# A change to a kernel

A Trainium2 kernel in Tile for eight cores. Each change is traced through the code before it is run; then its result is given, and at the end why.

## The inputs

From the reference program:

~~~python
D_MODEL = 2048
BATCH = 1
SEQ = 256
DEPTH = 2
N_META = 16
GRID_W = 64
GLA_HEADS = 4
GLA_DK = 128
GLA_DV = 256
GLA_RANK = 16
GLA_TAU = 16.0
GLA_CHUNK = 64
NA_HEADS = 16
NA_DH = 64
NA_WIN_H = 8
NA_WIN_W = 16
NA_QB = 16
NA_KB = 32
D_FF = 4 * D_MODEL
DEEPNORM_ALPHA = (2 * DEPTH) ** 0.25
DEEPNORM_BETA = (8 * DEPTH) ** -0.25
LN_EPS = 1e-5
MIX_WIDTH = GLA_HEADS * GLA_DV + NA_HEADS * NA_DH
PROJ_SIZES = (GLA_HEADS * GLA_DK, GLA_HEADS * GLA_DK, GLA_HEADS * GLA_DV, GLA_HEADS * GLA_DV,
              2 * GLA_RANK, NA_HEADS * NA_DH, NA_HEADS * NA_DH, NA_HEADS * NA_DH)
kernel_name = "hybrid_gla_natten_deepnorm_encoder"
_drawn_inputs = setup_float32
def setup_float32(seed: int = 0) -> dict:
    key = jax.random.key(0)
    ks = jax.random.split(key, 14)
    nrm = jax.random.normal
    f32 = jnp.float32
    p_total = sum(PROJ_SIZES)
    return {
        "x": nrm(ks[0], (BATCH, SEQ, D_MODEL), f32),
        "meta": nrm(ks[1], (N_META, D_MODEL), f32),
        "w_in": nrm(ks[2], (DEPTH, D_MODEL, p_total), f32) * D_MODEL ** -0.5,
        "gla_w_up": nrm(ks[3], (DEPTH, 2, GLA_RANK, GLA_HEADS * GLA_DK), f32) * GLA_RANK ** -0.5,
        "gla_b_up": 0.1 * nrm(ks[4], (DEPTH, 2, GLA_HEADS * GLA_DK), f32),
        "gla_norm_w": 1.0 + 0.02 * nrm(ks[5], (DEPTH, GLA_DV), f32),
        "na_rel_bias": 0.1 * nrm(ks[6], (DEPTH, NA_HEADS, 2 * NA_WIN_H - 1, 2 * NA_WIN_W - 1), f32),
        "w_out": nrm(ks[7], (DEPTH, MIX_WIDTH, D_MODEL), f32) * (MIX_WIDTH ** -0.5 * DEEPNORM_BETA),
        "ln1_w": 1.0 + 0.02 * nrm(ks[8], (DEPTH, D_MODEL), f32),
        "ln1_b": 0.02 * nrm(ks[9], (DEPTH, D_MODEL), f32),
        "w_ff1": nrm(ks[10], (DEPTH, D_MODEL, D_FF), f32) * D_MODEL ** -0.5,
        "w_ff2": nrm(ks[11], (DEPTH, D_FF, D_MODEL), f32) * (D_FF ** -0.5 * DEEPNORM_BETA),
        "ln2_w": 1.0 + 0.02 * nrm(ks[12], (DEPTH, D_MODEL), f32),
        "ln2_b": 0.02 * nrm(ks[13], (DEPTH, D_MODEL), f32),
    }
def setup_float32(seed=0):
    import zlib
    import numpy as np
    out = dict(_drawn_inputs(seed))
    spreads = {}
    factors = {'gla_b_up': 6.293, 'gla_norm_w': 8.0, 'na_rel_bias': 8.0}
    for name, (base, spread) in spreads.items():
        noise = np.random.default_rng([zlib.crc32(name.encode()), seed]).standard_normal(out[name].shape)
        drawn = base * np.exp(spread * noise) if base else spread * noise
        out[name] = __import__('jax').numpy.asarray(drawn.astype(out[name].dtype))
    for name, factor in factors.items():
        out[name] = (out[name] * factor).astype(out[name].dtype)
    return out
def setup_inputs():
    return {k: jnp.asarray(v).astype(jnp.bfloat16) for k, v in setup_float32(0).items()}
~~~

## The kernel

This version passes the check below. Parts that the changes do not touch are left out, as marked.

~~~python
from concourse import mybir, bass
AX = ("core_a", "core_b", "hbm")
NC8 = 8
T = 272
TP = 274
NM = 16
D = 2048
KT = 16
DEPTH = 2
ALPHA = (2 * DEPTH) ** 0.25
EPS = 1e-5
NEG = -30000.0
LEVELS = [32, 64, 128, 256]
def input_shard_spec():
    return {
        "gla_w_up": (None, None, None, ("core_a", "core_b")),
        "gla_b_up": (None, None, ("core_a", "core_b")),
        "gla_norm_w": (None, "hbm"),
        "na_rel_bias": (None, AX, None, None),
        "w_out": (None, None, AX),
        "w_ff1": (None, None, AX),
        "w_ff2": (None, AX, None),
    }
def mk(ap, off, dims):
    return bass.AP(ap.tensor, ap.offset + off, [list(ap.ap[0])] + [list(d) for d in dims])
def kernel(tc, ins, outs):
    nc = tc.nc
    bf = mybir.dt.bfloat16
    f32 = mybir.dt.float32
    u16 = mybir.dt.uint16
    ACT = mybir.ActivationFunctionType
    OP = mybir.AluOpType
    AXX = mybir.AxisListType.X
    G = [list(range(NC8))]
    V, S, P, PE, SY = nc.vector, nc.scalar, nc.gpsimd, nc.tensor, nc.sync
    out = outs[0]
    with (
# ... lines 38 to 45 left out
        tc.tile_pool(name="dr", bufs=1, space=bass.MemoryType.DRAM) as drp,
    ):
# ... lines 48 to 54 left out
        prow = cp.tile([32, 128], bf, name="prow")
        lrow = cp.tile([128, 128], bf, name="lrow")
        wup = cp.tile([32, DEPTH, 2, 128], bf, name="wup")
        V.memset(prow[:], 0.0)
        V.memset(wup[:], 0.0)
        LN = ("ln1_w", "ln1_b", "ln2_w", "ln2_b")
        for i, n in enumerate(LN):
            S.dma_start(out=lrow[32 * i:32 * i + 32, :], in_=ins[n][:, :].rearrange("l (f p) -> (l f) p", p=128))
        S.dma_start(out=prow[16:18, :], in_=ins["gla_norm_w"][:, :])
        S.dma_start(out=prow[18:22, :], in_=ins["gla_b_up"][:, :, :].rearrange("l z p -> (l z) p"))
        for z in range(2):
            S.dma_start(out=wup[16 * z:16 * z + 16, :, z, :], in_=ins["gla_w_up"][:, z].rearrange("l r p -> r l p"))
        stage_x = ap.tile([128, 2, 8, T], bf, name="stage_x", tag="stage")
        xtok = stage_x[:].rearrange("p a b c -> p (a b c)")[:, 0:4096].rearrange("p (a d) -> p a d", a=2)
        mtok = wp.tile([16, D], bf, name="mtok", tag="s3")
        SY.dma_start(out=xtok[:, 0, :], in_=ins["x"][0, 0:128, :])
        SY.dma_start(out=xtok[:, 1, :], in_=ins["x"][0, 128:256, :])
        SY.dma_start(out=mtok[:], in_=ins["meta"][:, :])
        NCOL = 928
        SEG = {"lr": 0, "gq": 32, "gk": 160, "gv": 288, "nq": 416, "nk": 544, "nv": 672, "gr": 800}
        def gate(dma, inst):
            if inst is not None:
                tc.add_manual_dep(dma.ins, inst.ins.name, mybir.DependencyInfo(mybir.DependencyClass.Sync, mybir.DependencyReason.DATA), reason="pace")
        def chunks_win(l, slot_tag, halves):
            wt = wp.tile([128, KT, NCOL], bf, name=f"win{l}", tag=slot_tag)
            wsrc = ins["w_in"][l].rearrange("(kt p) c -> p kt c", p=128)
            col = {
                "lr": 3072, "gq": hd128, "gk": hd128 + 512, "gv": pid128 + 1024, "gr": pid128 + 2048,
                "nq": pid128 + 3104, "nk": pid128 + 4128, "nv": pid128 + 5152,
            }
            win[l] = wt
            todo = []
            for n in ORDER:
                w = 32 if n == "lr" else 128
                c = col[n]
                nh = 1 if n == "lr" else halves
                st = KT // nh
                for h in range(nh):
                    ks = slice(h * st, h * st + st)
                    src = wsrc[:, ks, c:c + w] if isinstance(c, int) else wsrc[:, ks, bass.ds(c, w)]
                    todo.append((wt[:, ks, SEG[n]:SEG[n] + w], src))
            return todo
        def chunks_wout(l):
            wt = wp.tile([128, KT, 256], bf, name=f"wout{l}", tag=f"wout{l}")
            wout[l] = wt
            src = ins["w_out"][l].rearrange("(kt p) c -> p kt c", p=128)
            return [(wt[:, k:k + 8, :], src[:, k:k + 8, :]) for k in range(0, KT, 8)]
        def chunks_ff1(l, tag):
            wt = wp.tile([128, KT, 1024], bf, name=f"ff1{l}", tag=tag)
            wff1[l] = wt
            src = ins["w_ff1"][l].rearrange("(kt p) c -> p kt c", p=128)
            return [(wt[:, k:k + 8, c:c + 256], src[:, k:k + 8, c:c + 256]) for c in range(0, 1024, 256) for k in (0, 8)]
        def chunks_ff2(l, tag):
            wt = wp.tile([128, 8, 2048], bf, name=f"ff2{l}", tag=tag)
            wff2[l] = wt
            src = ins["w_ff2"][l].rearrange("(kt p) c -> p kt c", p=128)
            return [(wt[:, k:k + 1, :], src[:, k:k + 1, :]) for k in range(8)]
        def pump(todo, n, inst=None):
            for _ in range(min(n, len(todo))):
                o, i = todo.pop(0)
                d = SY.dma_start(out=o, in_=i)
                gate(d, inst)
        win = [None, None]
        wout = [None, None]
        wff1 = [None, None]
        wff2 = [None, None]
        ORDER = ("lr", "gq", "gk", "nq", "nk", "gv", "nv", "gr")
        q_win0 = chunks_win(0, "s1", 1)
        pump(q_win0, 99)
        ident = cp.tile([128, 128], bf, name="ident")
        P.memset(ident[:], 1.0)
        P.affine_select(out=ident[:], in_=ident[:], pattern=[[1, 128]], compare_op=OP.is_equal, fill=0.0, base=0, channel_multiplier=-1)
        ones_b = cp.tile([128, 1], bf, name="ones_b")
        V.memset(ones_b[:], 1.0)
        lnc = cp.tile([8, 128], f32, name="lnc")
        V.memset(lnc[:], 1.0 / D)
        lnm = cp.tile([8, 128], f32, name="lnm")
        V.memset(lnm[:], -1.0 / D)
        epsc = cp.tile([128, 1], f32, name="epsc")
        V.memset(epsc[:], EPS)
        blk = ap.tile([8, 4, 128], f32, name="blk", tag="asb")
        P.memset(blk[:], 1.0 / 256)
        P.affine_select(out=blk[:], in_=blk[:], pattern=[[-2, 4], [0, 128]], compare_op=OP.is_ge, fill=0.0, base=0, channel_multiplier=1)
        P.affine_select(out=blk[:], in_=blk[:], pattern=[[2, 4], [0, 128]], compare_op=OP.is_ge, fill=0.0, base=1, channel_multiplier=-1)
        pairm = cp.tile([8, 128], f32, name="pairm")
        mdiag = cp.tile([128, 4, 128], bf, name="mdiag")
        P.memset(mdiag[:], 1.0)
        for i in range(4):
            v = mdiag[:, i, :].rearrange("p (b u) -> p b u", u=16)
            P.affine_select(out=v, in_=v, pattern=[[-16, 8], [0, 16]], compare_op=OP.is_ge, fill=0.0, base=0, channel_multiplier=1)
            P.affine_select(out=v, in_=v, pattern=[[16, 8], [0, 16]], compare_op=OP.is_ge, fill=0.0, base=15, channel_multiplier=-1)
            sg = 1 if i % 2 == 0 else -1
            P.affine_select(out=mdiag[:, i, :], in_=mdiag[:, i, :], pattern=[[sg, 128]], compare_op=OP.is_ge, fill=0.0, base=0, channel_multiplier=-sg)
        rsb = wp.tile([64, 28, 128], bf, name="rsb", tag="s2")
        V.memset(rsb[:], NEG)
        rb = ins["na_rel_bias"]
        for l in range(DEPTH):
            for h in range(2):
                src = rb[l, h, 4:11, :].partition_broadcast(64)
                P.dma_start(out=rsb[:, (2 * l + h) * 7:(2 * l + h) * 7 + 7, 48:79], in_=src)
        scr = drp.tile([64, 3584], bf, name="scr")
        P.dma_start(out=scr[:], in_=rsb[:].rearrange("c a b -> c (a b)"))
        bt = cp.tile([128, 4, 6, 64], bf, name="bt")
        for half in range(2):
            for lh in range(4):
                base = scr[:]
                src = bass.AP(base.tensor, base.offset + lh * 896 + (1 - half) * 128 + 63, [[3583, 64], [128, 6], [1, 64]])
                P.dma_start(out=bt[64 * half:64 * half + 64, lh, :, :], in_=src)
        wmask = cp.tile([128, 64], bf, name="wmask")
        P.memset(wmask[:], 0.0)
        for half in range(2):
            pr = slice(64 * half, 64 * half + 64)
            P.affine_select(out=wmask[pr, 0:48], in_=wmask[pr, 0:48], pattern=[[1, 48]], compare_op=OP.is_ge, fill=NEG, base=8, channel_multiplier=-1)
            P.affine_select(out=wmask[pr, 16:64], in_=wmask[pr, 16:64], pattern=[[-1, 48]], compare_op=OP.is_ge, fill=NEG, base=7 - 16, channel_multiplier=1)
        btv = bt[:].rearrange("p a b c -> p (a b) c")
        P.tensor_tensor(out=btv, in0=btv, in1=mk(wmask[:], 0, [[0, 24], [1, 64]]), op=OP.add)
        k0 = cp.tile([128, 2, T], bf, name="k0")
        q0 = cp.tile([128, 2, T], bf, name="q0")
        P.memset(k0[:], 0.0)
        P.memset(q0[:], 0.0)
        td = cp.tile([128, 4, 128], bf, name="td")
        tt = cp.tile([16, 2, 16], bf, name="tt")
        P.memset(td[:], 0.0)
        P.memset(tt[:], 0.0)
        C = cp.tile([128, 2 * (T + 1)], f32, name="C")
        V.memset(C[:], 0.0)
        ga = cp.tile([128, 5, 2, 17], f32, name="ga")
        V.memset(ga[:], 0.0)
        onesT = cp.tile([128, 1], f32, name="onesT")
        V.memset(onesT[:], 1.0)
        V.tensor_copy(pairm[:], blk[:, bass.ds(hd, 1), :].rearrange("p a b -> p (a b)"))
        def lncol(which, l, j):
            return pown[:, 2 * which + l, j:j + 1]
        hT = ap.tile([128, KT, TP], bf, name="hT")
        ex = ap.tile([128, 16, T], bf, name="ex", tag="ex")
        hown = ap.tile([128, 2, T], f32, name="hown")
        for g in range(0, KT, 3):
            n = min(3, KT - g)
            pt = pa.tile([128, 3, T], bf, name="pt", tag="pa")
# ... lines 194 to 202 left out
        pp = pa.tile([128, 32], bf, name="pp", tag="pa")
        PE.transpose(pp[:], prow[:], ident[0:32, 0:32])
        pcol = cp.tile([128, 32], f32, name="pcol")
        V.tensor_copy(pcol[:], pp[:])
        pl = pa.tile([128, 128], bf, name="pl", tag="pa")
        PE.transpose(pl[:], lrow[:], ident[:])
        wcol = cp.tile([128, 128], bf, name="wcol")
        V.tensor_copy(wcol[:], pl[:])
        pown = cp.tile([128, 8, 2], f32, name="pown")
        V.tensor_copy(pown[:], wcol[:].rearrange("p (a f) -> p a f", f=16)[:, :, bass.ds(pid2, 2)])
        id2 = cp.tile([2, 2], f32, name="id2")
        V.tensor_copy(id2[:], ident[0:2, 0:2])
        V.tensor_copy(hown[:], hT[:, bass.ds(pid2, 2), 0:T])
        q_out0 = chunks_wout(0)
        pump(q_out0, 99)
        q_ff10 = chunks_ff1(0, "s2")
        pump(q_ff10, 99)
        def allgather(dst, src, pattern="R p f -> S p R f"):
            with tc.collective(replica_groups=G, shared_outs=[dst], sems=1) as cc:
                (recv,) = cc.sems
                inc = cc.remote_dma_broadcast_einops(dst, src, remote_sem=recv, repeat=pattern)
                cc.wait_inc(recv, inc, acquire=[dst])
        def alltoall(dst, src):
            with tc.collective(replica_groups=G, shared_outs=[dst], sems=1) as cc:
                (recv,) = cc.sems
                inc = cc.remote_dma_broadcast_einops(dst, src, remote_sem=recv, rearrange="R p S f -> S p R f")
                cc.wait_inc(recv, inc, acquire=[dst])
        st_rx = ap.tile([8, 2, T], f32, name="st_rx")
        ss_rx = ap.tile([8, T], f32, name="ss_rx")
        def layernorm(z, which, l, lo):
            n = T - lo
            zb = t1.tile([128, 2, T], bf, name="zb", tag="zb")
            sq = t1.tile([128, 2, T], bf, name="sq", tag="sq")
            V.tensor_copy(zb[:, :, lo:], z[:, :, lo:])
            S.activation(out=sq[:, :, lo:], in_=z[:, :, lo:], func=ACT.Square)
            st = ap.tile([1, 2, T], f32, name="st", tag="lg")
            for i, src in enumerate((zb, sq)):
                ps = pa.tile([128, 512], f32, name="ps_st", tag="pa")
                for j in range(2):
                    PE.matmul(ps[0:1, 0:n], lhsT=ones_b[:], rhs=src[:, j, lo:], start=(j == 0), stop=(j == 1))
                V.tensor_copy(st[:, i, lo:], ps[0:1, 0:n])
            allgather(st_rx[:, :, lo:], st[:, :, lo:], "R p a f -> S (R p) a f")
            mu = pa.tile([128, 512], f32, name="mu", tag="pa")
            e2 = pa.tile([128, 512], f32, name="e2", tag="pa")
            PE.matmul(mu[:, 0:n], lhsT=lnc[:], rhs=st_rx[:, 0, lo:], start=True, stop=True)
            PE.matmul(e2[:, 0:n], lhsT=lnc[:], rhs=st_rx[:, 1, lo:], start=True, stop=True)
            msq = t1.tile([128, T], f32, name="msq", tag="rm")
            rstd = t1.tile([128, T], f32, name="rstd", tag="rstd")
            S.activation(out=msq[:, 0:n], in_=mu[:, 0:n], func=ACT.Square)
            V.scalar_tensor_tensor(out=rstd[:, 0:n], in0=e2[:, 0:n], scalar=EPS, in1=msq[:, 0:n], op0=OP.add, op1=OP.subtract)
            V.tensor_scalar(out=rstd[:, 0:n], in0=rstd[:, 0:n], scalar1=EPS, scalar2=None, op0=OP.max)
            S.activation(out=rstd[:, 0:n], in_=rstd[:, 0:n], func=ACT.Ln)
            S.activation(out=rstd[:, 0:n], in_=rstd[:, 0:n], func=ACT.Exp, scale=-0.5)
            zc = ap.tile([128, 2, T], f32, name="zc", tag="xg")
            for j in range(2):
                V.tensor_tensor(out=zc[:, j, 0:n], in0=z[:, j, lo:], in1=mu[:, 0:n], op=OP.subtract)
                V.tensor_tensor(out=zc[:, j, 0:n], in0=zc[:, j, 0:n], in1=rstd[:, 0:n], op=OP.mult)
                V.tensor_scalar(out=hown[:, j, lo:], in0=zc[:, j, 0:n], scalar1=lncol(2 * which, l, j), scalar2=lncol(2 * which + 1, l, j), op0=OP.mult, op1=OP.add)
            hb = t1.tile([128, 2, T], bf, name="hb", tag="zb")
            S.copy(hb[:, :, lo:], hown[:, :, lo:])
            dst8 = mk(hT[:], lo, [[2 * TP, 8], [TP, 2], [1, n]])
            allgather(dst8, hb[:, :, lo:], "R p j f -> S p R j f")
        negmu = ap.tile([128, T], f32, name="negmu")
        rstd_ = ap.tile([128, T], f32, name="rstd_")
        lnv = ap.tile([128, T], f32, name="lnv")
        def ln_send(z, j, which, l, lo):
            n = T - lo
            zw = tp.tile([128, T], bf, name="zw")
            S.activation(out=zw[:, 0:n], in_=z[:, j, lo:], func=ACT.Copy, scale=lncol(2 * which, l, j))
            allgather(mk(hT[:], j * TP + lo, [[2 * TP, 8], [1, n]]), zw[:, 0:n])
            if j == 0:
                stt["zb"] = t1.tile([128, 2, T], bf, name="zb", tag="zb")
                stt["sq"] = t1.tile([128, 2, T], bf, name="sq", tag="sq")
            V.tensor_copy(stt["zb"][:, j, lo:], z[:, j, lo:])
            S.activation(out=stt["sq"][:, j, lo:], in_=z[:, j, lo:], func=ACT.Square)
        stt = {}
        def ln_stats(z, which, l, lo, rows):
            n = T - lo
            st = ap.tile([1, 2, T], f32, name="st", tag="lg")
            for i, src in enumerate((stt["zb"], stt["sq"])):
                ps = pa.tile([128, 512], f32, name="ps_st", tag="pa")
                for j in range(2):
                    PE.matmul(ps[0:1, 0:n], lhsT=ones_b[:], rhs=src[:, j, lo:], start=(j == 0), stop=(j == 1))
                V.tensor_copy(st[:, i, lo:], ps[0:1, 0:n])
            allgather(st_rx[:, :, lo:], st[:, :, lo:], "R p a f -> S (R p) a f")
            mu = pa.tile([128, 512], f32, name="mu", tag="pa")
            e2 = pa.tile([128, 512], f32, name="e2", tag="pa")
            PE.matmul(mu[:, 0:n], lhsT=lnm[:], rhs=st_rx[:, 0, lo:], start=True, stop=True)
            PE.matmul(e2[:, 0:n], lhsT=lnc[:], rhs=st_rx[:, 1, lo:], start=True, stop=True)
            S.copy(negmu[:, lo:], mu[:, 0:n])
            msq = t1.tile([128, T], f32, name="msq", tag="rm")
            S.activation(out=msq[:, lo:], in_=mu[:, 0:n], func=ACT.Square)
            V.scalar_tensor_tensor(out=lnv[:, lo:], in0=e2[:, 0:n], scalar=EPS, in1=msq[:, lo:], op0=OP.add, op1=OP.subtract)
            V.tensor_scalar(out=lnv[:, lo:], in0=lnv[:, lo:], scalar1=EPS, scalar2=None, op0=OP.max)
            S.activation(out=lnv[:, lo:], in_=lnv[:, lo:], func=ACT.Ln)
            S.activation(out=rstd_[:, lo:], in_=lnv[:, lo:], func=ACT.Exp, scale=-0.5)
            mr = None
            if rows:
                sd = t1.tile([2, T], f32, name="sd", tag="rm")
                mr = cp.tile([2, T], bf, name="mr")
                S.activation(out=sd[:], in_=lnv[0:2, :], func=ACT.Exp, scale=0.5)
                V.tensor_scalar(out=sd[:], in0=sd[:], scalar1=id2[:, 1:2], scalar2=None, op0=OP.mult)
                V.scalar_tensor_tensor(out=mr[:], in0=negmu[0:2, :], scalar=id2[:, 0:1], in1=sd[:], op0=OP.mult, op1=OP.add)
            for j in range(2):
                P.tensor_tensor(out=hown[:, j, lo:], in0=z[:, j, lo:], in1=negmu[:, lo:], op=OP.add)
                P.tensor_tensor(out=hown[:, j, lo:], in0=hown[:, j, lo:], in1=rstd_[:, lo:], op=OP.mult)
                P.tensor_scalar(out=hown[:, j, lo:], in0=hown[:, j, lo:], scalar1=lncol(2 * which, l, j), scalar2=lncol(2 * which + 1, l, j), op0=OP.mult, op1=OP.add)
            return mr
        def set_wb(which, l):
            for i in range(2):
                c = (2 * which + i) * 32 + 16 * l
                V.tensor_copy(hT[:, :, T + i], wcol[:, c:c + 16])
        for l in range(DEPTH):
            last = l == DEPTH - 1
            lo = NM if last else 0
            nt = T - lo
            W = win[l]
            q_rest = []
            def proj(name, w=128):
                ps = pm.tile([128, 512], f32, name="ps_proj", tag="pm")
                for k in range(KT):
                    mm = PE.matmul(ps[0:w, 0:T], lhsT=W[:, k, SEG[name]:SEG[name] + w], rhs=hT[:, k, 0:T], start=(k == 0), stop=(l == 0 and k == KT - 1))
                    if l == 1 and k % 8 == 0:
                        if name == "lr" and k == 0:
                            pump(q_pre, 99, mm)
                            q_rest.extend(chunks_wout(1))
                            q_rest.extend(chunks_ff1(1, "s2"))
                        elif name not in ("gr",):
                            pump(q_rest, 1, mm)
                if l == 1:
                    PE.matmul(ps[0:w, 0:T], lhsT=cdr[:, SEG[name]:SEG[name] + w], rhs=mr[:], start=False, stop=True)
                return ps
            def evac(dst, ps, scale=1.0, w=128):
                if l == 0:
                    S.activation(out=dst, in_=ps[0:w, 0:T], func=ACT.Copy, scale=scale)
                elif scale == 1.0:
                    V.tensor_tensor(out=dst, in0=ps[0:w, 0:T], in1=rstd_[0:w, :], op=OP.mult)
                else:
                    V.scalar_tensor_tensor(out=dst, in0=ps[0:w, 0:T], scalar=scale, in1=rstd_[0:w, :], op0=OP.mult, op1=OP.mult)
            ps_lr = proj("lr", 32)
            lr = tp.tile([32, T], bf, name="lr")
            evac(lr[:], ps_lr, w=32)
            xg = ap.tile([128, 2, T], f32, name="xg", tag="xg")
            lg = ap.tile([128, 2, T], f32, name="lg", tag="lg")
            for z in range(2):
                psg = pa.tile([128, 512], f32, name="psg", tag="pa")
                PE.matmul(psg[:, 0:T], lhsT=wup[:, l, z, :], rhs=lr[:], start=True, stop=True)
                i = 18 + 2 * l + z
                V.tensor_scalar(out=xg[:, z, :], in0=psg[:, 0:T], scalar1=pcol[:, i:i + 1], scalar2=-159.0, op0=OP.add, op1=OP.max)
# ... lines 352 to 358 left out
            q2 = ap.tile([128, 2, T], bf, name="q2", tag="q2")
# ... lines 360 to 362 left out
            kk = ap.tile([128, T], bf, name="kk")
            evac(kk[:], ps_k)
            Ca = C[:]
            dg = tp.tile([128, 2, T], f32, name="arg", tag="arg")
            V.tensor_tensor(out=mk(dg[:], 0, [[T, 2], [16, 17], [1, 16]]), in0=mk(Ca, 1, [[T, 2], [16, 17], [1, 16]]), in1=mk(Ca, 8, [[273, 2], [16, 17], [0, 16]]), op=OP.subtract)
            E = ap.tile([128, 4, T], bf, name="E")
# ... lines 369 to 375 left out
            gx = tp.tile([128, 5, 2, 17], f32, name="gx")
            S.activation(out=gx[:], in_=ga[:], func=ACT.Abs)
            gb = tp.tile([128, 5, 2, 17], bf, name="gb")
            S.activation(out=gb[:], in_=gx[:], func=ACT.Exp, scale=-1.0 / 16)
            qd = ap.tile([128, 2, T], bf, name="qd")
            kd = ap.tile([128, 2, T], bf, name="kd")
            V.tensor_tensor(out=qd[:], in0=E[:, 0:2, :], in1=q2[:], op=OP.mult)
            V.tensor_tensor(out=kd[:], in0=E[:, 2:4, :], in1=mk(kk[:], 0, [[0, 2], [1, T]]), op=OP.mult)
            kt_ = ap.tile([128, 4, 2, T], bf, name="kt_", tag="u")
            qt_ = ap.tile([128, 4, 2, T], bf, name="qt_", tag="z")
            for li, SS in enumerate(LEVELS):
                H, nb, p16 = SS // 2, 256 // SS, SS // 16
                hb = p16 // 2
                for z in range(2):
                    for dst, src, late in (((kt_, kd, z == 1), (qt_, qd, z == 0)) if li else ((k0, kd, z == 1), (q0, qd, z == 0))):
                        o = H if late else 0
                        dd = [[SS, nb], [16, hb], [1, 16]]
                        V.tensor_tensor(out=mk(dst[:], (2 * max(li - 1, 0) + z) * T + o, dd), in0=mk(src[:], z * T + o, dd), in1=mk(gb[:], (2 * li + z) * 17 + (hb if late else 0), [[p16, nb], [1, hb], [0, 16]]), op=OP.mult)
            for z in range(2):
                for dst, src, late in ((kt_, kd, z == 1), (qt_, qd, z == 0)):
                    o, nb = (256, 1) if late else (0, 16)
                    dd = [[16, nb], [1, 16]]
                    V.tensor_tensor(out=mk(dst[:], (6 + z) * T + o, dd), in0=mk(src[:], z * T + o, dd), in1=mk(gb[:], (8 + z) * 17 + o // 16, [[1, nb], [0, 16]]), op=OP.mult)
            ps_nq = proj("nq")
            nq = ap.tile([128, T], bf, name="nq")
            evac(nq[:], ps_nq, 0.125)
            ps_nk = proj("nk")
            nk = ap.tile([128, T], bf, name="nk")
            evac(nk[:], ps_nk)
            npt = []
            for hh in range(2):
                pr = slice(64 * hh, 64 * hh + 64)
                ps4 = []
                for qt in range(2):
                    sp = pn.tile([128, 512], f32, name="sp", tag="pn")
                    PE.matmul(sp[:, 0:T], lhsT=nq[pr, 16 + 128 * qt:144 + 128 * qt], rhs=nk[pr, :], start=True, stop=False)
                    bsl = bt[:, 2 * l + hh, 2 - 2 * qt:6 - 2 * qt, :].rearrange("p a b -> p (a b)")
                    PE.matmul(sp[:, 16:T], lhsT=ident[:], rhs=bsl, start=False, stop=True)
                    nmx = tp.tile([128, 1], f32, name="nmx")
                    V.tensor_reduce(out=nmx[:], in_=sp[:, 0:T], axis=AXX, op=OP.max, negate=True)
                    pe_ = tp.tile([128, T], bf, name="pe_")
                    sm = tp.tile([128, 1], f32, name="sm")
# ... lines 418 to 421 left out
                if not last:
                    sp = pn.tile([128, 512], f32, name="sp", tag="pn")
                    PE.matmul(sp[0:16, 0:16], lhsT=nq[pr, 0:16], rhs=nk[pr, 0:16], start=True, stop=True)
                    nmx = tp.tile([128, 1], f32, name="nmx")
                    V.tensor_reduce(out=nmx[0:16], in_=sp[0:16, 0:16], axis=AXX, op=OP.max, negate=True)
                    pem = tp.tile([16, 16], bf, name="pem")
                    sm = tp.tile([128, 1], f32, name="sm")
# ... lines 429 to 431 left out
                pT = pn.tile([128, 3, T], bf, name="pT", tag="pn")
                for qt in range(2):
                    for i, (c0, cn) in enumerate(((16, 128), (144, 128), (0, 16))):
                        PE.transpose(pT[0:cn, i, 16 + 128 * qt:144 + 128 * qt], ps4[qt][:, c0:c0 + cn], ident[:])
                if not last:
                    PE.transpose(pT[0:16, 2, 0:16], pem[:], ident[0:16, 0:16])
                pts = tp.tile([128, 3, T], bf, name="pts")
                V.tensor_copy(pts[:, 0:2, 16:], pT[:, 0:2, 16:])
                S.copy(pts[0:16, 2, lo:], pT[0:16, 2, lo:])
                npt.append(pts)
            ps_v = proj("gv")
            vT = tp.tile([128, T], bf, name="vT")
            evac(vT[:], ps_v)
            pv = pa.tile([128, 3, 128], bf, name="pv", tag="pa")
            PE.transpose(pv[:, 0, :], vT[:, 0:128], ident[:])
            PE.transpose(pv[:, 1, :], vT[:, 128:256], ident[:])
            PE.transpose(pv[0:16, 2, :], vT[:, 256:272], ident[:])
            gvt = ap.tile([128, 3, 128], bf, name="gvt")
            V.tensor_copy(gvt[:, 0:2, :], pv[:, 0:2, :])
            V.tensor_copy(gvt[0:16, 2, :], pv[0:16, 2, :])
            ps_nv = proj("nv")
            nvT = tp.tile([128, T], bf, name="vT")
            evac(nvT[:], ps_nv)
            pv = pa.tile([128, 3, 128], bf, name="pv", tag="pa")
            PE.transpose(pv[:, 0, :], nvT[:, 16:144], ident[:])
            PE.transpose(pv[:, 1, :], nvT[:, 144:272], ident[:])
            PE.transpose(pv[0:16, 2, :], nvT[:, 0:16], ident[:])
            nvt = ap.tile([128, 3, 128], bf, name="nvt")
            V.tensor_copy(nvt[:, 0:2, :], pv[:, 0:2, :])
            V.tensor_copy(nvt[0:16, 2, :], pv[0:16, 2, :])
            ps_r = proj("gr")
            rm = t1.tile([128, T], f32, name="rm", tag="rm")
            rw = ap.tile([128, T], f32, name="rw")
            sr = ap.tile([128, T], f32, name="sr")
            rr = sr
            evac(rr[:], ps_r)
            V.tensor_scalar(out=rm[:], in0=rr[:], scalar1=-80.0, scalar2=None, op0=OP.max)
            S.activation(out=rw[:], in_=rr[:], func=ACT.Copy, scale=pcol[:, 16 + l:17 + l])
            S.activation(out=rm[:], in_=rm[:], func=ACT.Exp, scale=-1.0)
            S.activation(out=rm[:], in_=rm[:], func=ACT.Ln, bias=1.0)
            S.activation(out=rm[:], in_=rm[:], func=ACT.Exp, scale=-1.0)
            V.tensor_tensor(out=sr[:], in0=rw[:], in1=rm[:], op=OP.mult)
            FB = pa.tile([128, 4, 128], f32, name="FB", tag="pa")
            for s in range(2):
                for z in range(2):
                    PE.matmul(FB[:, 2 * s + z, :], lhsT=kd[:, z, 128 * s:128 * s + 128], rhs=qd[:, z, 128 * s:128 * s + 128], start=True, stop=True)
            V.copy_predicated(td[:], mdiag[:].bitcast(u16), FB[:])
            A = [pa.tile([128, 512], f32, name=f"A{i}", tag="pa") for i in range(3)]
            for s in range(2):
                o = 128 * s
                for z in range(2):
                    K_, Q_ = kt_[:, 1, z], qt_[:, 1, z]
                    ko, qo = (0, 64) if z == 0 else (64, 0)
                    PE.matmul(A[s][ko:ko + 64, o + qo:o + qo + 64], lhsT=K_[:, o + ko:o + ko + 64], rhs=Q_[:, o + qo:o + qo + 64], start=True, stop=True)
                    K_, Q_ = kt_[:, 0, z], qt_[:, 0, z]
                    for i in range(2):
                        ko, qo = (64 * i, 64 * i + 32) if z == 0 else (64 * i + 32, 64 * i)
                        PE.matmul(A[s][ko:ko + 32, o + qo:o + qo + 32], lhsT=K_[:, o + ko:o + ko + 32], rhs=Q_[:, o + qo:o + qo + 32], start=True, stop=True, tile_position=(0, ko))
                for i in range(4):
                    for z in range(2):
                        K_, Q_ = k0[:, z], q0[:, z]
# ... lines 493 to 501 left out
            asb = ap.tile([128, 3, T], bf, name="asb", tag="asb")
            S.copy(asb[:, 0, :], A[0][:, 0:T])
            V.tensor_copy(asb[:, 1, :], A[1][:, 0:T])
            S.copy(asb[0:16, 2, 0:256], A[2][0:16, 0:256])
            V.copy_predicated(tt[:], mdiag[0:16, 0:2, 0:16].bitcast(u16), A[2][0:16, 256:288].rearrange("p (a b) -> p a b", a=2))
            ps_o = pm.tile([128, 512], f32, name="ps_o", tag="pm")
            PE.matmul(ps_o[:, 0:T], lhsT=gvt[:, 0, :], rhs=asb[:, 0, :], start=True, stop=False)
            PE.matmul(ps_o[:, 0:T], lhsT=gvt[:, 1, :], rhs=asb[:, 1, :], start=False, stop=False)
            PE.matmul(ps_o[:, 0:256], lhsT=gvt[0:16, 2, :], rhs=asb[0:16, 2, 0:256], start=False, stop=False)
            for s in range(2):
                for z in range(2):
                    PE.matmul(ps_o[:, 128 * s:128 * s + 128], lhsT=gvt[:, s, :], rhs=td[:, 2 * s + z, :], start=False, stop=False)
            for z in range(2):
                PE.matmul(ps_o[:, 256:272], lhsT=gvt[0:16, 2, :], rhs=tt[:, z, :], start=False, stop=(z == 1))
            osb = ap.tile([128, T], f32, name="osb")
            osq = t1.tile([128, T], bf, name="osq", tag="sq")
            V.tensor_copy(osb[:], ps_o[:, 0:T])
            S.activation(out=osq[:], in_=ps_o[:, 0:T], func=ACT.Square)
            ps_s = pa.tile([128, 512], f32, name="ps_s", tag="pa")
            PE.matmul(ps_s[0:1, 0:T], lhsT=ones_b[:], rhs=osq[:], start=True, stop=True)
            sst = t1.tile([1, T], f32, name="sst", tag="sst")
            V.tensor_copy(sst[:], ps_s[0:1, 0:T])
            allgather(ss_rx[:], sst[:], "R p f -> S (R p) f")
            ynps = pm.tile([128, 512], f32, name="ynps", tag="pm")
            for hh in range(2):
                pr = slice(64 * hh, 64 * hh + 64)
                pts = npt[hh]
                PE.matmul(ynps[pr, lo:T], lhsT=nvt[0:16, 2, pr], rhs=pts[0:16, 2, lo:], start=True, stop=False)
                for i in range(2):
                    PE.matmul(ynps[pr, 16:T], lhsT=nvt[:, i, pr], rhs=pts[:, i, 16:], start=False, stop=(i == 1))
            yn = tp.tile([128, T], bf, name="yn")
            S.copy(yn[:, lo:], ynps[:, lo:T])
            allgather(ex[:, 8:16, lo:], yn[:, lo:])
            pump(q_rest, 99)
            ms = pa.tile([128, 512], f32, name="ms", tag="pa")
            PE.matmul(ms[:, 0:T], lhsT=pairm[:], rhs=ss_rx[:], start=True, stop=True)
            rs = t1.tile([128, T], f32, name="rs", tag="rstd")
            S.activation(out=rs[:], in_=ms[:, 0:T], func=ACT.Ln, bias=epsc[:])
            S.activation(out=rs[:], in_=rs[:], func=ACT.Exp, scale=-0.5)
            V.tensor_tensor(out=osb[:], in0=osb[:], in1=sr[:], op=OP.mult)
            yg = tp.tile([128, T], bf, name="yg")
            V.tensor_tensor(out=yg[:], in0=osb[:], in1=rs[:], op=OP.mult)
            allgather(ex[:, 0:8, lo:], yg[:, lo:])
            set_wb(0, l)
            z1 = ap.tile([128, 2, T], f32, name="z1", tag="z")
            for j in range(2):
                ps = pm.tile([128, 512], f32, name="ps_mix", tag="pm")
                for k in (*range(8, 16), *range(8)):
                    mm = PE.matmul(ps[:, 0:nt], lhsT=wout[l][:, k, 128 * j:128 * j + 128], rhs=ex[:, k, lo:], start=(k == 8), stop=(k == 7))
                    if l == 0 and j == 0 and k == 8:
                        q_pre = chunks_ff2(0, "s3")
                        pump(q_pre, 2, mm)
                V.scalar_tensor_tensor(out=z1[:, j, lo:], in0=hown[:, j, lo:], scalar=ALPHA, in1=ps[:, 0:nt], op0=OP.mult, op1=OP.add)
                ln_send(z1, j, 0, l, lo)
            ln_stats(z1, 0, l, lo, False)
            u = ap.tile([128, 8, T], bf, name="u", tag="u")
            for m in range(8):
                ps = pm.tile([128, 512], f32, name="ps_ff1", tag="pm")
                for k in range(KT):
                    mm = PE.matmul(ps[:, 0:nt + 2], lhsT=wff1[l][:, k, 128 * m:128 * m + 128], rhs=hT[:, k, lo:], start=(k == 0), stop=(k == KT - 1))
                    if k == 0:
                        if l == 0:
                            if m == 0:
                                q_pre.extend(chunks_win(1, "s1", 2))
                            pump(q_pre, 2 if m > 1 else 1, mm)
                        else:
                            if m == 0:
                                q_ff21 = chunks_ff2(1, "s3")
                            pump(q_ff21, 2 if m < 2 else 1, mm)
                cd = tp.tile([128, 2], f32, name="cd")
                V.tensor_copy(cd[:], ps[:, nt:nt + 2])
                rl = tp.tile([128, T], f32, name="rl", tag="arg")
                V.scalar_tensor_tensor(out=rl[:, 0:nt], in0=negmu[:, lo:], scalar=cd[:, 0:1], in1=ps[:, 0:nt], op0=OP.mult, op1=OP.add)
                V.tensor_tensor(out=rl[:, 0:nt], in0=rl[:, 0:nt], in1=rstd_[:, lo:], op=OP.mult)
                S.activation(out=rl[:, 0:nt], in_=rl[:, 0:nt], func=ACT.Relu, bias=cd[:, 1:2])
                S.activation(out=u[:, m, lo:], in_=rl[:, 0:nt], func=ACT.Square)
            stg = ap.tile([128, 2, 8, T], bf, name="stg", tag="stage")
            z2 = ap.tile([128, 2, T], f32, name="z2", tag="z")
            for j in range(2):
                for r in range(8):
                    ft = 2 * r + j
                    ps = pm.tile([128, 512], f32, name="ps_ff2", tag="pm")
                    for k in range(8):
                        mm = PE.matmul(ps[:, 0:nt], lhsT=wff2[l][:, k, 128 * ft:128 * ft + 128], rhs=u[:, k, lo:], start=(k == 0), stop=(k == 7))
                        if k == 0 and l == 0 and r < 5:
                            pump(q_pre, 1, mm)
                    if r % 2 == 0:
                        V.tensor_copy(stg[:, j, r, lo:], ps[:, 0:nt])
                    else:
                        S.copy(stg[:, j, r, lo:], ps[:, 0:nt])
                alltoall(ex[:, 8 * j:8 * j + 8, lo:], stg[:, j, :, lo:])
            mr = None
            for j in range(2):
                ps = pm.tile([128, 512], f32, name="ps_sum", tag="pm")
                for r in range(8):
                    PE.matmul(ps[:, 0:nt], lhsT=ident[:], rhs=ex[:, 8 * j + r, lo:], start=(r == 0), stop=(r == 7))
                V.scalar_tensor_tensor(out=z2[:, j, lo:], in0=hown[:, j, lo:], scalar=ALPHA, in1=ps[:, 0:nt], op0=OP.mult, op1=OP.add)
                if not last:
                    ln_send(z2, j, 1, l, lo)
            if last:
                layernorm(z2, 1, l, lo)
            else:
                mr = ln_stats(z2, 1, l, lo, True)
                cdr = cp.tile([2, NCOL], bf, name="cdr")
                for h in range(2):
                    ps = pm.tile([128, 512], f32, name="ps_cd", tag="pm")
                    for k in range(KT):
                        PE.matmul(ps[0:2, 0:464], lhsT=mk(wcol[:], 64 + 16 * l + k, [[32, 2]]), rhs=win[1][:, k, 464 * h:464 * h + 464], start=(k == 0), stop=(k == KT - 1))
                    V.tensor_copy(cdr[:, 464 * h:464 * h + 464], ps[0:2, 0:464])
        for qt in range(2):
            ob = ap.tile([128, D], bf, name="ob", tag="stage" if qt == 0 else "ex")
            for g in range(0, KT, 8):
                po = pa.tile([128, 8, 128], bf, name="po", tag="pa")
                for i in range(8):
                    PE.transpose(po[:, i, :], hT[:, g + i, 16 + 128 * qt:144 + 128 * qt], ident[:])
                if g == 0:
                    V.tensor_copy(ob[:, 0:1024], po[:].rearrange("p a b -> p (a b)"))
                else:
                    S.copy(ob[:, 1024:2048], po[:].rearrange("p a b -> p (a b)"))
            SY.dma_start(out=out[0, 128 * qt:128 * qt + 128, :], in_=ob[:])
~~~

## The check

Each version is built for the chip and then run in the instruction-level simulator with its race detector on. The run must end, and the outputs must be finite and agree with the reference within bounds. A version can fail by a data race, a semaphore race, a deadlock, NaN or inf, wrong values, a read of memory that it has not written, or a refusal by the build. The simulator fills memory that was never written with NaN and refuses most reads of bytes that still belong to an earlier tile. Tile gives a tile its slot at its first write; tiles of one tag take their slots in the order in which the code first writes them, while other ready work may be reordered; a deadlock over slots is found when the kernel is built. The race detector takes semaphore waits and drains, with what follows from them, as order. Queue order serves between TensorE's matmuls and transposes, except in the row-tile case below; on another engine it does not order a compute instruction's write after an earlier compute instruction's read, whatever the distance. It also counts as data races, when nothing orders them, two engines on one PSUM bank and 32-partition quadrant, reads included; two matmuls from different row tiles of one tiling mode into one bank and quadrant; and two Pool instructions in which different Q7 cores both read or both write the same 16 partitions, the cores being counted from each operand's start partition. A wait on an engine's compute instruction covers its earlier compute instructions. Most reads of SBUF or PSUM bytes last written under another tensor's name are refused, padding included.

## Change 1, to the kernel above

~~~diff
--- before.py
+++ after.py
@@ -120,7 +120,29 @@
         wff2 = [None, None]
         ORDER = ("lr", "gq", "gk", "nq", "nk", "gv", "nv", "gr")
         q_win0 = chunks_win(0, "s1", 1)
+        rsb = wp.tile([64, 28, 128], bf, name="rsb", tag="s2")
+        V.memset(rsb[:], NEG)
+        scr = [drp.tile([64, 1792], bf, name=f"scr{l}") for l in range(DEPTH)]
+        bt = cp.tile([128, 4, 6, 64], bf, name="bt")
+        def bias_rows(l, eng):
+            for h in range(2):
+                i = (2 * l + h) * 7
+                eng.dma_start(out=rsb[:, i:i + 7, 48:79], in_=ins["na_rel_bias"][l, h, 4:11, :].partition_broadcast(64))
+        def bias_scratch(l, eng):
+            eng.dma_start(out=scr[l][:], in_=rsb[:, 14 * l:14 * l + 14, :].rearrange("c a b -> c (a b)"))
+        def bias_skew(l, eng):
+            base = scr[l][:]
+            for half in range(2):
+                for h in range(2):
+                    src = bass.AP(base.tensor, base.offset + h * 896 + (1 - half) * 128 + 63, [[1791, 64], [128, 6], [1, 64]])
+                    eng.dma_start(out=bt[64 * half:64 * half + 64, 2 * l + h, :, :], in_=src)
+        bias_rows(0, SY)
+        pump(q_win0, 2)
+        bias_scratch(0, SY)
+        pump(q_win0, 2)
+        bias_skew(0, SY)
         pump(q_win0, 99)
+        bias_rows(1, SY)
         ident = cp.tile([128, 128], bf, name="ident")
         P.memset(ident[:], 1.0)
         P.affine_select(out=ident[:], in_=ident[:], pattern=[[1, 128]], compare_op=OP.is_equal, fill=0.0, base=0, channel_multiplier=-1)
@@ -145,29 +167,16 @@
             P.affine_select(out=v, in_=v, pattern=[[16, 8], [0, 16]], compare_op=OP.is_ge, fill=0.0, base=15, channel_multiplier=-1)
             sg = 1 if i % 2 == 0 else -1
             P.affine_select(out=mdiag[:, i, :], in_=mdiag[:, i, :], pattern=[[sg, 128]], compare_op=OP.is_ge, fill=0.0, base=0, channel_multiplier=-sg)
-        rsb = wp.tile([64, 28, 128], bf, name="rsb", tag="s2")
-        V.memset(rsb[:], NEG)
-        rb = ins["na_rel_bias"]
-        for l in range(DEPTH):
-            for h in range(2):
-                src = rb[l, h, 4:11, :].partition_broadcast(64)
-                P.dma_start(out=rsb[:, (2 * l + h) * 7:(2 * l + h) * 7 + 7, 48:79], in_=src)
-        scr = drp.tile([64, 3584], bf, name="scr")
-        P.dma_start(out=scr[:], in_=rsb[:].rearrange("c a b -> c (a b)"))
-        bt = cp.tile([128, 4, 6, 64], bf, name="bt")
-        for half in range(2):
-            for lh in range(4):
-                base = scr[:]
-                src = bass.AP(base.tensor, base.offset + lh * 896 + (1 - half) * 128 + 63, [[3583, 64], [128, 6], [1, 64]])
-                P.dma_start(out=bt[64 * half:64 * half + 64, lh, :, :], in_=src)
         wmask = cp.tile([128, 64], bf, name="wmask")
         P.memset(wmask[:], 0.0)
         for half in range(2):
             pr = slice(64 * half, 64 * half + 64)
             P.affine_select(out=wmask[pr, 0:48], in_=wmask[pr, 0:48], pattern=[[1, 48]], compare_op=OP.is_ge, fill=NEG, base=8, channel_multiplier=-1)
             P.affine_select(out=wmask[pr, 16:64], in_=wmask[pr, 16:64], pattern=[[-1, 48]], compare_op=OP.is_ge, fill=NEG, base=7 - 16, channel_multiplier=1)
-        btv = bt[:].rearrange("p a b c -> p (a b) c")
-        P.tensor_tensor(out=btv, in0=btv, in1=mk(wmask[:], 0, [[0, 24], [1, 64]]), op=OP.add)
+        def bias_mask(l):
+            btv = bt[:, 2 * l:2 * l + 2].rearrange("p a b c -> p (a b) c")
+            P.tensor_tensor(out=btv, in0=btv, in1=mk(wmask[:], 0, [[0, 12], [1, 64]]), op=OP.add)
+        bias_mask(0)
         k0 = cp.tile([128, 2, T], bf, name="k0")
         q0 = cp.tile([128, 2, T], bf, name="q0")
         P.memset(k0[:], 0.0)
@@ -216,6 +225,11 @@
         q_out0 = chunks_wout(0)
         pump(q_out0, 99)
         q_ff10 = chunks_ff1(0, "s2")
+        pump(q_ff10, 2)
+        bias_scratch(1, SY)
+        pump(q_ff10, 3)
+        bias_skew(1, SY)
+        bias_mask(1)
         pump(q_ff10, 99)
         def allgather(dst, src, pattern="R p f -> S p R f"):
             with tc.collective(replica_groups=G, shared_outs=[dst], sems=1) as cc:
@@ -330,7 +344,7 @@
                         elif name not in ("gr",):
                             pump(q_rest, 1, mm)
                 if l == 1:
-                    PE.matmul(ps[0:w, 0:T], lhsT=cdr[:, SEG[name]:SEG[name] + w], rhs=mr[:], start=False, stop=True)
+                    PE.matmul(ps[0:w, 0:T], lhsT=cdr[:, ORDER.index(name), 0:w], rhs=mr[:], start=False, stop=True)
                 return ps
             def evac(dst, ps, scale=1.0, w=128):
                 if l == 0:
@@ -390,12 +404,12 @@
                     for dst, src, late in (((kt_, kd, z == 1), (qt_, qd, z == 0)) if li else ((k0, kd, z == 1), (q0, qd, z == 0))):
                         o = H if late else 0
                         dd = [[SS, nb], [16, hb], [1, 16]]
-                        V.tensor_tensor(out=mk(dst[:], (2 * max(li - 1, 0) + z) * T + o, dd), in0=mk(src[:], z * T + o, dd), in1=mk(gb[:], (2 * li + z) * 17 + (hb if late else 0), [[p16, nb], [1, hb], [0, 16]]), op=OP.mult)
+                        (V if src is kd else P).tensor_tensor(out=mk(dst[:], (2 * max(li - 1, 0) + z) * T + o, dd), in0=mk(src[:], z * T + o, dd), in1=mk(gb[:], (2 * li + z) * 17 + (hb if late else 0), [[p16, nb], [1, hb], [0, 16]]), op=OP.mult)
             for z in range(2):
                 for dst, src, late in ((kt_, kd, z == 1), (qt_, qd, z == 0)):
                     o, nb = (256, 1) if late else (0, 16)
                     dd = [[16, nb], [1, 16]]
-                    V.tensor_tensor(out=mk(dst[:], (6 + z) * T + o, dd), in0=mk(src[:], z * T + o, dd), in1=mk(gb[:], (8 + z) * 17 + o // 16, [[1, nb], [0, 16]]), op=OP.mult)
+                    (V if src is kd else P).tensor_tensor(out=mk(dst[:], (6 + z) * T + o, dd), in0=mk(src[:], z * T + o, dd), in1=mk(gb[:], (8 + z) * 17 + o // 16, [[1, nb], [0, 16]]), op=OP.mult)
             ps_nq = proj("nq")
             nq = ap.tile([128, T], bf, name="nq")
             evac(nq[:], ps_nq, 0.125)
@@ -447,8 +461,8 @@
             PE.transpose(pv[:, 1, :], vT[:, 128:256], ident[:])
             PE.transpose(pv[0:16, 2, :], vT[:, 256:272], ident[:])
             gvt = ap.tile([128, 3, 128], bf, name="gvt")
-            V.tensor_copy(gvt[:, 0:2, :], pv[:, 0:2, :])
-            V.tensor_copy(gvt[0:16, 2, :], pv[0:16, 2, :])
+            S.copy(gvt[:, 0:2, :], pv[:, 0:2, :])
+            S.copy(gvt[0:16, 2, :], pv[0:16, 2, :])
             ps_nv = proj("nv")
             nvT = tp.tile([128, T], bf, name="vT")
             evac(nvT[:], ps_nv)
@@ -457,20 +471,20 @@
             PE.transpose(pv[:, 1, :], nvT[:, 144:272], ident[:])
             PE.transpose(pv[0:16, 2, :], nvT[:, 0:16], ident[:])
             nvt = ap.tile([128, 3, 128], bf, name="nvt")
-            V.tensor_copy(nvt[:, 0:2, :], pv[:, 0:2, :])
-            V.tensor_copy(nvt[0:16, 2, :], pv[0:16, 2, :])
+            S.copy(nvt[:, 0:2, :], pv[:, 0:2, :])
+            S.copy(nvt[0:16, 2, :], pv[0:16, 2, :])
             ps_r = proj("gr")
             rm = t1.tile([128, T], f32, name="rm", tag="rm")
             rw = ap.tile([128, T], f32, name="rw")
             sr = ap.tile([128, T], f32, name="sr")
             rr = sr
             evac(rr[:], ps_r)
-            V.tensor_scalar(out=rm[:], in0=rr[:], scalar1=-80.0, scalar2=None, op0=OP.max)
+            P.tensor_scalar(out=rm[:], in0=rr[:], scalar1=-80.0, scalar2=None, op0=OP.max)
             S.activation(out=rw[:], in_=rr[:], func=ACT.Copy, scale=pcol[:, 16 + l:17 + l])
             S.activation(out=rm[:], in_=rm[:], func=ACT.Exp, scale=-1.0)
             S.activation(out=rm[:], in_=rm[:], func=ACT.Ln, bias=1.0)
             S.activation(out=rm[:], in_=rm[:], func=ACT.Exp, scale=-1.0)
-            V.tensor_tensor(out=sr[:], in0=rw[:], in1=rm[:], op=OP.mult)
+            P.tensor_tensor(out=sr[:], in0=rw[:], in1=rm[:], op=OP.mult)
             FB = pa.tile([128, 4, 128], f32, name="FB", tag="pa")
             for s in range(2):
                 for z in range(2):
@@ -515,7 +529,6 @@
                 PE.matmul(ps_o[:, 256:272], lhsT=gvt[0:16, 2, :], rhs=tt[:, z, :], start=False, stop=(z == 1))
             osb = ap.tile([128, T], f32, name="osb")
             osq = t1.tile([128, T], bf, name="osq", tag="sq")
-            V.tensor_copy(osb[:], ps_o[:, 0:T])
             S.activation(out=osq[:], in_=ps_o[:, 0:T], func=ACT.Square)
             ps_s = pa.tile([128, 512], f32, name="ps_s", tag="pa")
             PE.matmul(ps_s[0:1, 0:T], lhsT=ones_b[:], rhs=osq[:], start=True, stop=True)
@@ -538,7 +551,7 @@
             rs = t1.tile([128, T], f32, name="rs", tag="rstd")
             S.activation(out=rs[:], in_=ms[:, 0:T], func=ACT.Ln, bias=epsc[:])
             S.activation(out=rs[:], in_=rs[:], func=ACT.Exp, scale=-0.5)
-            V.tensor_tensor(out=osb[:], in0=osb[:], in1=sr[:], op=OP.mult)
+            V.tensor_tensor(out=osb[:], in0=ps_o[:, 0:T], in1=sr[:], op=OP.mult)
             yg = tp.tile([128, T], bf, name="yg")
             V.tensor_tensor(out=yg[:], in0=osb[:], in1=rs[:], op=OP.mult)
             allgather(ex[:, 0:8, lo:], yg[:, lo:])
@@ -563,11 +576,11 @@
                         if l == 0:
                             if m == 0:
                                 q_pre.extend(chunks_win(1, "s1", 2))
-                            pump(q_pre, 2 if m > 1 else 1, mm)
+                            pump(q_pre, 2 if m > 1 else 0, mm)
                         else:
                             if m == 0:
                                 q_ff21 = chunks_ff2(1, "s3")
-                            pump(q_ff21, 2 if m < 2 else 1, mm)
+                            pump(q_ff21, 2 if m > 1 else 0, mm)
                 cd = tp.tile([128, 2], f32, name="cd")
                 V.tensor_copy(cd[:], ps[:, nt:nt + 2])
                 rl = tp.tile([128, T], f32, name="rl", tag="arg")
@@ -583,7 +596,7 @@
                     ps = pm.tile([128, 512], f32, name="ps_ff2", tag="pm")
                     for k in range(8):
                         mm = PE.matmul(ps[:, 0:nt], lhsT=wff2[l][:, k, 128 * ft:128 * ft + 128], rhs=u[:, k, lo:], start=(k == 0), stop=(k == 7))
-                        if k == 0 and l == 0 and r < 5:
+                        if k == 0 and l == 0 and r < 5 - j:
                             pump(q_pre, 1, mm)
                     if r % 2 == 0:
                         V.tensor_copy(stg[:, j, r, lo:], ps[:, 0:nt])
@@ -591,6 +604,23 @@
                         S.copy(stg[:, j, r, lo:], ps[:, 0:nt])
                 alltoall(ex[:, 8 * j:8 * j + 8, lo:], stg[:, j, :, lo:])
             mr = None
+            if not last:
+                cdr = cp.tile([2, 8, 128], bf, name="cdr")
+                cdc = cp.tile([128, 16], bf, name="cdc")
+                pcd = pa.tile([128, 16], f32, name="pcd", tag="pa")
+                for ui, n in enumerate(ORDER):
+                    w = 32 if n == "lr" else 128
+                    for k in range(KT):
+                        PE.matmul(pcd[0:w, 2 * ui:2 * ui + 2], lhsT=win[1][:, k, SEG[n]:SEG[n] + w], rhs=mk(wcol[:], 64 + 16 * l + k, [[32, 2]]), start=(k == 0), stop=(k == KT - 1))
+                V.tensor_copy(cdc[0:32, 0:2], pcd[0:32, 0:2])
+                V.tensor_copy(cdc[:, 2:16], pcd[:, 2:16])
+                pcr = pa.tile([2, 8, 128], bf, name="pcr", tag="pa")
+                for ui, n in enumerate(ORDER):
+                    w = 32 if n == "lr" else 128
+                    PE.transpose(pcr[:, ui, 0:w], cdc[0:w, 2 * ui:2 * ui + 2], ident[0:w, 0:w])
+                V.tensor_copy(cdr[:, 0, 0:32], pcr[:, 0, 0:32])
+                V.tensor_copy(cdr[:, 1:4], pcr[:, 1:4])
+                S.copy(cdr[:, 4:8], pcr[:, 4:8])
             for j in range(2):
                 ps = pm.tile([128, 512], f32, name="ps_sum", tag="pm")
                 for r in range(8):
@@ -602,12 +632,6 @@
                 layernorm(z2, 1, l, lo)
             else:
                 mr = ln_stats(z2, 1, l, lo, True)
-                cdr = cp.tile([2, NCOL], bf, name="cdr")
-                for h in range(2):
-                    ps = pm.tile([128, 512], f32, name="ps_cd", tag="pm")
-                    for k in range(KT):
-                        PE.matmul(ps[0:2, 0:464], lhsT=mk(wcol[:], 64 + 16 * l + k, [[32, 2]]), rhs=win[1][:, k, 464 * h:464 * h + 464], start=(k == 0), stop=(k == KT - 1))
-                    V.tensor_copy(cdr[:, 464 * h:464 * h + 464], ps[0:2, 0:464])
         for qt in range(2):
             ob = ap.tile([128, D], bf, name="ob", tag="stage" if qt == 0 else "ex")
             for g in range(0, KT, 8):
~~~

### Trace

1. The diff, hunk by hunk:
 - Bias set-up: `rsb` (tag "s2") moves ahead of the weight stream. `scr` splits into two [64, 1792] DRAM tiles, and the bias DMAs move from Pool's queue to SY.
 - Mask: one Pool add over 24 rows becomes `bias_mask(l)` over 12.
 - `q_ff10`: two chunks, `bias_scratch(1)`, three chunks, `bias_skew(1)`, `bias_mask(1)`, the rest.
 - `proj` reads `cdr[:, ORDER.index(name), 0:w]`.
 - The `qt_`/`q0` products, the clamp of `rm` and the final `sr` product go to Pool. The `gvt`/`nvt` copies go to ScalarE.
 - The copy of `ps_o` into `osb` goes; the product reads `ps_o` directly.
 - Pump counts change in ff1 and ff2.
 - `cdr` is built before `ps_sum`, through `pcd`, `cdc`, `pcr` (two "pa" tiles).

2. Skew arithmetic. A row of `scr[l]` is 14*128 = 1792, and the step 1791 moves one column left per row. The column is h*896 + (1-half)*128 + 63 - c + 128a + b. For c=0, h=1, half=0, a=5, b=63 it is 896+128+63+640+63 = 1790, inside 1792. For c=63, h=0, half=1, a=b=0 it is 0. A middle point, c=31, h=0, half=0, a=2, b=10, gives 128+63-31+256+10 = 426. These are the old columns with the l part removed. Every byte of `rsb` is set by the memset, so the scratch copy reads nothing unwritten.

3. Does `bias_rows(1)` disturb `bias_scratch(0)`? It writes rows 14 to 27 of `rsb`, and the copy reads rows 0 to 13. They are disjoint. Completion between the DMAs is not given by the SY queue, but Tile tracks `rsb`, `scr` and `bt` and waits on semaphores.

4. Slot "s2". `pump(q_ff10, 2)` first writes `ff10` in the tag of `rsb`, and the code issues `bias_scratch(1, SY)`, a reader of `rsb`, afterwards. The pool's buffer count is in the omitted lines; take one slot. Is that a cycle? The release of `rsb` needs `bias_scratch(1)`, which needs `bias_rows(1)` and the memset, and neither needs `ff10`. The copy writes `scr1`, not an "s2" tile, so it is not a first write in that tag. The blocked chunk has no slot, while the copy is ready and may be put ahead of it on SY. The dependency graph has no cycle. The early chunks are simply delayed; this remains the point resting most on the scheduler.

5. Mask. `bt[:, 2*l:2*l+2]` is 2*6 = 12 rows of 64, matching `[[0, 12], [1, 64]]`. `bias_mask(1)` follows `bias_skew(1)` by data and precedes the PE reads of layer 1. The half-1 `affine_select` on `wmask` starts at partition 64, so its cores differ from those of the add. The add reads what it wrote, a tracked dependency, so the wait separates them; the second add lies behind or waits likewise.

6. Pool products. Operands `qd`, `gb`, `q0`, `qt_` are SBUF, start at partition 0 and have at most three free dims, so Pool may hold them. First trip li=0, z=0: `q0`, late, o=16, dims [32,8],[16,1],[1,16]. Middle trip li=2, z=0: SS=128, late, o=64, offset 2T+64. Last level li=3, z=1: `qt_` offset 5T, early. The meta loop then writes 6T and 7T. All lie within 8T. `qd` comes from VectorE and `gb` from ScalarE, both tracked. `kt_`/`k0` stay on VectorE in separate tiles.

7. Is there a Pool write after a Pool read in slot "z"? In `ln_stats` Pool reads `z2`, and layer 1's `qt_` then takes that slot. After each read of `z`, the next Pool operation consumes the resulting `hown`, so its wait on that producer also covers the read. The slot release depends on every accessor besides. Ordered.

8. `rr = sr`: Pool reads `rr` into `rm`, later Pool writes `sr`. The first Exp on ScalarE waits for Pool's clamp, and Pool's last product waits for the third ScalarE activation on `rm`. The chain of waits orders read before write, and also covers the `rw` read. Both operands are SBUF, as Pool requires.

9. `ps_o` lives longer. VectorE now reads one PSUM input and one SBUF input (`sr`), which is legal. ScalarE's Square reads the same bank, and Tile serializes two engines on one bank of a tensor. `ynps` takes another "pm" slot or waits; the product needs only `ps_o` and `sr`, not a later "pm" tile. `osb` is fully written before `yg` reads it. ScalarE copies of `pv` read 16-bit PSUM at aligned addresses and write only the parts read later.

10. Pumps. Layer 0: 8 ff2 chunks less 2 leave 6; adding 15 for `win1` gives 21. m=0,1 pump none, m=2..7 pump 12, leaving 9; j=0 pumps 5 and j=1 pumps 4. Zero remain, before `pcd` reads `win[1]`. The six ff2 chunks are out by m=4. Layer 1: 8 chunks go out over m=2..5, before ff2. Nothing is read unwritten.

11. `pcd`. Each group writes [w, 2] columns, sixteen matmuls, then the next starts. The Trainium skill's PSUM page says the first matmul clears the bits, not the data; each group is finished before the next start, so earlier columns survive. For k=15 the moving columns are 79 and 111 of `wcol`, in range. For "lr" only partitions 0..31 are written, and only `pcd[0:32, 0:2]` is read; likewise `cdc[0:32, 0:2]` by its transpose.

12. `pcr` is [2, 8, 128] bf16 = 2048 bytes, one bank. Transposes have even counts at 4-byte starts. "lr" reads back only 0:32. VectorE and ScalarE read the same bank but are serialized. `cdr` rows 0, 1:4 and 4:8 match `ORDER`, with the same single rounding to bf16. "pa" holds at least three tiles already (`A`), and these two release without needing later ones. SBUF growth is about 200 bytes plus padding.

13. Weighing: no certain fault was found. The riskiest new access is `bias_scratch(1, SY)` behind `ff10`'s first write in "s2", closed by its depending only on `bias_rows(1, SY)` and the memset. Next is the rewrite of `sr` on Pool, closed by the `rm` chain. The forecast is a pass, with a slot deadlock at build as the chief residual risk.

Verdict before the run: it passes the check (chance of passing: 77 in 100).

### Result

The version passed the check.

## Why change 1 passed

A near version read memory that it had not written, or went out of bounds:

~~~text
concourse.bass_interp.WorkerFailure: Worker process crashed during simulation: 1 (exit code 1), 2 (exit code 1), 3 (exit code 1), 4 (exit code 1), 5 (exit code 1), 6 (exit code 1), 7 (exit code 1), 8 (exit code 1)
Worker 1 raised RuntimeError: Attempt to read data for sbuf tensor bt_148 (id: 13) accessed memory that's uninitialized
(The other workers' errors are in this exception's `raised`, and on stderr.)
~~~

From that version to this one:

~~~diff
--- before.py
+++ after.py
@@ -174,7 +174,8 @@
             P.affine_select(out=wmask[pr, 0:48], in_=wmask[pr, 0:48], pattern=[[1, 48]], compare_op=OP.is_ge, fill=NEG, base=8, channel_multiplier=-1)
             P.affine_select(out=wmask[pr, 16:64], in_=wmask[pr, 16:64], pattern=[[-1, 48]], compare_op=OP.is_ge, fill=NEG, base=7 - 16, channel_multiplier=1)
-        for l in range(DEPTH):
+        def bias_mask(l):
             btv = bt[:, 2 * l:2 * l + 2].rearrange("p a b c -> p (a b) c")
             P.tensor_tensor(out=btv, in0=btv, in1=mk(wmask[:], 0, [[0, 12], [1, 64]]), op=OP.add)
+        bias_mask(0)
         k0 = cp.tile([128, 2, T], bf, name="k0")
         q0 = cp.tile([128, 2, T], bf, name="q0")
@@ -229,4 +230,5 @@
         pump(q_ff10, 3)
         bias_skew(1, SY)
+        bias_mask(1)
         pump(q_ff10, 99)
         def allgather(dst, src, pattern="R p f -> S p R f"):
~~~

The easiest place to break is the mask add on layer 1's half of `bt`. `P.tensor_tensor(out=btv, in0=btv, ...)` works in place, so it reads `bt[:, 2 * l:2 * l + 2]`. For l=1 those bytes are first filled by `bias_skew(1, SY)`, now placed among the `q_ff10` chunks, long after the mask set-up.

The near version ran `for l in range(DEPTH):` at the mask set-up. Its l=1 add then came before any write of that half, and the simulator refused: "sbuf tensor bt_148 ... accessed memory that's uninitialized". The message names the tensor and not the reader; only those lines differ, and every other read of that half is traced after `bias_skew(1, SY)`, so the reader is the l=1 add.

The deciding rule comes from the message and the check: an in-place operation reads its output's bytes, so they must be written by an earlier line. Tile orders a read after the writes traced before it and cannot supply a write traced later. The passing version calls `bias_mask(0)` at the set-up, after `bias_skew(0, SY)`, and `bias_mask(1)` directly after `bias_skew(1, SY)`. The kernel before the change was protected by one 24-row add after all eight skew DMAs.

On a chip the near version's late skew would also overwrite the masked half, leaving layer 1 without its window mask (not run).

The trace in hindsight. The forecast was right. Step 5 decided it: "`bias_mask(1)` follows `bias_skew(1)` by data and precedes the PE reads of layer 1". The closing step ranked another access, the `rsb` copy behind the "s2" slot, as riskiest, and gave the mask order no place there. Step 4 rested on an assumed slot count, since the pool's lines are left out, and on the scheduler putting a ready copy ahead of a blocked chunk; the pass shows the build met no slot deadlock there.

To carry over. When a loading sequence is split per layer and one part is moved later, check that every in-place operation on the loaded tile moves behind its own part's write, because it reads what it overwrites.
